# A change to a kernel

A Trainium2 kernel in Tile. Each change is traced through the code before it is run; then its result is given, and at the end why.

## The inputs

From the reference program:

~~~python
D_MODEL = 1024
BATCH = 1
SEQ = 1024
DEPTH = 2
GRID_W = 64
CTX_LEN = 256
HD = 64
D_A = D_MODEL // 2
D_B = D_MODEL - D_A
H_A = D_A // (2 * HD)
H_B = D_B // HD
QBLK = 128
WIN_R = 8
WIN_C = 16
ROPE_THETA = 10000.0
D_RNN = D_MODEL
N_RG_BLOCKS = 8
RG_BW = D_RNN // N_RG_BLOCKS
RG_C = 8.0
CONV_RNN = 4
D_FF = ((8 * D_MODEL // 3 + 127) // 128) * 128
CONV_FFN = 3
N_EVEN = (DEPTH + 1) // 2
N_ODD = DEPTH // 2
DEEPNORM_ALPHA = (2 * DEPTH) ** 0.25
DEEPNORM_BETA = (8 * DEPTH) ** -0.25
NORM_EPS = 1e-5
kernel_name = 'hybrid_diffattn_natten_rglru_dit'
_drawn_inputs = setup_inputs
def setup_inputs(seed: int = 0) -> dict:
    key = jax.random.key(seed)
    keys = list(jax.random.split(key, 40))
    f32 = jnp.float32
    def nrm(shape, scale):
        return jax.random.normal(keys.pop(), shape, f32) * scale
    u = jax.random.uniform(keys.pop(), (N_ODD, 2, D_RNN), f32, 0.81, 0.998)
    s = u ** (1.0 / RG_C)
    beta = DEEPNORM_BETA
    return {
        'x': nrm((BATCH, SEQ, D_MODEL), 1.0),
        'c': nrm((BATCH, D_MODEL), 1.0),
        'ctx': nrm((BATCH, CTX_LEN, D_MODEL), 1.0),
        'c_ctx': nrm((D_MODEL,), 1.0),
        'ada_w': nrm((DEPTH, D_MODEL, 6 * D_MODEL), 0.5 * D_MODEL ** -0.5),
        'ada_b': nrm((DEPTH, 6 * D_MODEL), 0.01),
        'ln1_g': 1.0 + nrm((DEPTH, D_MODEL), 0.02),
        'ln1_b': nrm((DEPTH, D_MODEL), 0.02),
        'ln2_g': 1.0 + nrm((DEPTH, D_MODEL), 0.02),
        'ln2_b': nrm((DEPTH, D_MODEL), 0.02),
        'ffn_w_up': nrm((DEPTH, D_MODEL, 2 * D_FF), D_MODEL ** -0.5),
        'ffn_conv_w': nrm((DEPTH, CONV_FFN, 2 * D_FF), CONV_FFN ** -0.5),
        'ffn_conv_b': nrm((DEPTH, 2 * D_FF), 0.01),
        'ffn_w_down': nrm((DEPTH, D_FF, D_MODEL), beta * D_FF ** -0.5),
        'att_w_in': nrm((N_EVEN, D_MODEL, 3 * (D_A + D_B)), D_MODEL ** -0.5),
        'att_w_out': nrm((N_EVEN, D_A + D_B, D_MODEL), beta * (D_A + D_B) ** -0.5),
        'diff_lq1': nrm((N_EVEN, HD), 0.1),
        'diff_lk1': nrm((N_EVEN, HD), 0.1),
        'diff_lq2': nrm((N_EVEN, HD), 0.1),
        'diff_lk2': nrm((N_EVEN, HD), 0.1),
        'diff_subln_g': 1.0 + nrm((N_EVEN, 2 * HD), 0.02),
        'na_rpb': nrm((N_EVEN, H_B, 2 * WIN_R - 1, 2 * WIN_C - 1), 0.02),
        'rnn_w_in': nrm((N_ODD, D_MODEL, 2 * D_RNN), D_MODEL ** -0.5),
        'rnn_conv_w': nrm((N_ODD, CONV_RNN, D_RNN), CONV_RNN ** -0.5),
        'rnn_conv_b': nrm((N_ODD, D_RNN), 0.01),
        'rg_a_param': jnp.log(s) - jnp.log1p(-s),
        'rg_wa': nrm((N_ODD, 2, N_RG_BLOCKS, RG_BW, RG_BW), RG_BW ** -0.5),
        'rg_ba': nrm((N_ODD, 2, N_RG_BLOCKS, RG_BW), 0.01),
        'rg_wx': nrm((N_ODD, 2, N_RG_BLOCKS, RG_BW, RG_BW), RG_BW ** -0.5),
        'rg_bx': nrm((N_ODD, 2, N_RG_BLOCKS, RG_BW), 0.01),
        'rnn_w_out': nrm((N_ODD, D_RNN, D_MODEL), beta * D_RNN ** -0.5),
    }
def setup_inputs(seed=0):
    import zlib
    import numpy as np
    out = dict(_drawn_inputs(seed))
    spreads = {}
    factors = {'ctx': 3.754,
     'ada_b': 5.01,
     'ffn_conv_b': 34.593,
     'diff_lq1': 8.0,
     'diff_lk1': 8.0,
     'diff_lq2': 8.0,
     'diff_lk2': 8.0,
     'diff_subln_g': 52.436,
     'na_rpb': 64.0,
     'rnn_conv_b': 8.0,
     'rg_ba': 64.0,
     'rg_bx': 64.0}
    for name, (base, spread) in spreads.items():
        noise = np.random.default_rng([zlib.crc32(name.encode()), seed]).standard_normal(out[name].shape)
        drawn = base * np.exp(spread * noise) if base else spread * noise
        out[name] = jnp.asarray(drawn.astype(out[name].dtype))
    for name, factor in factors.items():
        out[name] = (out[name] * factor).astype(out[name].dtype)
    return out
~~~

## The kernel

This version passes the check below. Parts that the changes do not touch are left out, as marked.

~~~python
from contextlib import ExitStack
import numpy as np
import concourse.bass as bass
import concourse.tile as tile
from concourse import mybir
F32 = mybir.dt.float32
F32R = mybir.dt.float32r
AF = mybir.ActivationFunctionType
ALU = mybir.AluOpType
AX = mybir.AxisListType
PSUM = bass.MemoryType.PSUM
DRAM = bass.MemoryType.DRAM
P = 128
D = 1024
KD = D // P
TL = 1024
TC = 256
T = TL + TC
NT = T // P
NTL = TL // P
GW = 64
DFF = 2816
KF = DFF // P
ALPHA = float(np.float32((2 * 2) ** 0.25))
EPS = 1e-5
LAM0 = 0.8 - 0.6
NEG = -1e30
CHUNKS = ((0, 512), (512, 512), (1024, 256))
LCHUNKS = CHUNKS[:2]
# ... lines 30 to 33 left out
C_RC = C_FC + 352
C_RG = C_RC + 40
# ... lines 36 to 52 stand in the diff
        return es.enter_context(self.tc.tile_pool(name=name, bufs=bufs, space=space, reuse_waits="tile"))
    def ld(self, out, in_):
        return self.nc.sync.dma_start(out=out, in_=in_)
# ... lines 56 to 69 stand in the diff
        mm(out, a[0], b[1], start=False, stop=False)
        mm(out, a[1], b[0], start=False, stop=last)
    def bcast_row(self, tile_, row):
        self.ld(tile_, row.to_broadcast([P, row.shape[-1]]))
    def setup(self):
        nc, c, a = self.nc, self.const, self.a
        self.ident = c.tile([P, P], F32, name="ident")
        self.ld(self.ident, a["ident"])
        self.cv = c.tile([P, C_END], F32, name="cv")
        self.ld(self.cv, a["cv"])
        self.sel = c.tile([5, 2 + 2 * P], F32, name="sel")
# ... lines 81 to 83 left out
        self.modc = [c.tile([P, 6, KD, 2], F32, name=f"modc{l}") for l in range(2)]
# ... lines 85 to 88 left out
        self.s4 = c.tile([P, KD, 4], F32R, name="s4")
# ... lines 90 to 93 left out
    def lnv(self, l, which):
        return self.cv[:, C_LN + (l * 4 + which) * 8:C_LN + (l * 4 + which) * 8 + 8]
    def fold(self, i, l_ln, ln, l_mod, sh, sc):
        nc = self.nc
        g = self.lnv(l_ln, ln).unsqueeze(2).to_broadcast([P, KD, 2])
        b = self.lnv(l_ln, ln + 1).unsqueeze(2).to_broadcast([P, KD, 2])
        m = self.modc[l_mod]
# ... lines 101 to 237 stand in the diff
            lp = pool.tile([P, 2, 64], F32, name="lp")
            nc.vector.tensor_mul(lp, lq[:, 0:2], lq[:, 2:4])
            ls = pool.tile([P, 2], F32, name="ls")
            nc.vector.tensor_reduce(ls, lp, axis=AX.X, op=ALU.add)
# ... lines 242 to 246 left out
            self.bcast_row(gv, a["subln"])
            nc.vector.tensor_scalar_mul(gv, gv, 1.0 - LAM0)
# ... lines 249 to 263 stand in the diff
                    else:
# ... lines 265 to 271 stand in the diff
                rr = pool.tile([P, 2], F32, name="rr", tag="rr", bufs=4)
                nc.vector.reciprocal(rr, ss)
                cf = pool.tile([P, 1], F32, name="cf", tag="cf", bufs=4)
                nc.vector.scalar_tensor_tensor(cf, ss[:, 0:1], rr[:, 1:2], nlam,
                                               op0=ALU.mult, op1=ALU.mult)
                p0, p1 = pr
                nc.vector.scalar_tensor_tensor(p0[:, :n], p1[:, :n], cf, p0[:, :n],
                                               op0=ALU.mult, op1=ALU.add)
                return p0, rr
            def back(h, b, p0, rr):
                v = heads[h][1]
                nk, kb0 = (NT, 0) if b < NTL else (2, NTL)
                wT = pool.tile([P, NT, P], F32, name="wT", tag="wT", bufs=2)
                for g0 in range(0, nk, 4):
                    gn = min(4, nk - g0)
                    pt = ps_t.tile([P, 4, P], F32, name="pt", tag="pt")
# ... lines 288 to 291 left out
                po = ps_t.tile([P, 4, P], F32, name="pt", tag="pt")[:, 0]
# ... lines 293 to 310 left out
    def turn_out(self, pool, psum, o, blk):
        nc = self.nc
        st = pool.tile([P, NT, P], F32, name="st", tag="st", bufs=1)
        for g0 in range(0, NT, 4):
            gn = min(4, NT - g0)
            ot = psum.tile([P, 4, P], F32, name="pt", tag="pt")
            for i in range(gn):
                nc.tensor.transpose(ot[:, i], o[:, g0 + i], self.ident)
            nc.scalar.copy(st[:, g0:g0 + gn], ot[:, :gn])
        self.ld(self.att_s[blk], st.rearrange("p t c -> p (t c)"))
    def pipeline(self, items, front, back, lag):
        got = {}
        for i in range(len(items) + lag):
            if i < len(items):
# ... lines 325 to 355 stand in the diff
            def front(pr, j, m):
                if j == 0 and m == 0:
                    load(pr)
                parts, _, bt, bi = heads[pr]
                kr0, nr = window(j)
                c0 = 768 - nr * GW
                ps = ps_s.tile([P, 1024], F32, name="ps", tag="ps")
                if nr:
                    n1 = 512 - c0
# ... lines 365 to 367 left out
                if nr:
                    b_ = bi[m] if nr == 9 else bt[m][:, kr0 - 2 * j + 7:kr0 - 2 * j + 7 + nr]
# ... lines 370 to 377 left out
            def back(pr, j, m, p, ss):
# ... lines 379 to 381 left out
                    outs["po"] = ps_o.tile([P, P], F32, name="po", tag="po")
# ... lines 383 to 392 left out
                for grp in ([blks] if blks else []) + [ctxb]:
                    pt = ps_t.tile([P, 4, P], F32, name="pt", tag="pt")
# ... lines 395 to 402 left out
                hs = slice(m * 64, m * 64 + 64)
# ... lines 404 to 407 left out
                if m == 1 and j == NT - 1:
                    self.turn_out(pool, ps_t, o, 4 + pr)
            self.pipeline([(pr, j, m) for pr in range(4) for j in range(NT) for m in range(2)],
                          front, back, LAG_N)
    def gates(self, pool, psum, l, which, n):
        nc = self.nc
        rows = pool.tile([5, D], F32, name="g_rows")
        self.ld(rows, self.gate_s[l, which])
        out = []
# ... lines 417 to 423 stand in the diff
            out.append(g)
        return out
    def ln_vecs(self, pool, l, which):
        out = []
        for i in range(2):
            t_ = pool.tile([P, D], F32, name=f"lnv{i}")
# ... lines 430 to 436 stand in the diff
            nc.vector.bn_stats(st[:, i], y[:, i * 512:i * 512 + 512])
        mv = pool.tile([P, nc.vector.BN_AGGR_DIM], F32, name="mv", tag="mv", bufs=2)
        nc.vector.bn_aggr(mv, st)
        rs = pool.tile([P, 1], F32, name="rs", tag="rs", bufs=2)
        nc.gpsimd.tensor_scalar_add(rs, mv[:, 1:2], EPS)
        nc.gpsimd.tensor_tensor(rs, rs, self.mhalf, op=ALU.pow)
        nc.vector.tensor_scalar(y, y, mv[:, 0:1], rs, op0=ALU.subtract, op1=ALU.mult)
        if x_out is not None:
            xn = pool.tile([P, D], F32, name="xn", tag="xn", bufs=2)
# ... lines 446 to 452 stand in the diff
            for g in range(2):
                pt = psum.tile([P, 4, P], F32, name="pt", tag="pt")
                for i in range(4):
                    k = g * 4 + i
                    nc.tensor.transpose(pt[:, i], y[:, k * P:(k + 1) * P], self.ident)
                for i in range(4):
                    k = g * 4 + i
                    if i % 2:
                        nc.scalar.activation(m[:, k], pt[:, i], AF.Identity, scale=A[:, k, s:s + 1],
                                             bias=B[:, k, s:s + 1])
# ... lines 463 to 510 stand in the diff
                    for t0, t1 in spans:
                        nc.vector.scalar_tensor_tensor(c[:, t0 + 1:t1], u[:, t0:t1 - 1], cvw[:, 0:1],
                                                       c[:, t0 + 1:t1], op0=ALU.mult, op1=ALU.add)
                        nc.vector.scalar_tensor_tensor(c[:, t0:t1 - 1], u[:, t0 + 1:t1], cvw[:, 2:3],
                                                       c[:, t0:t1 - 1], op0=ALU.mult, op1=ALU.add)
                    cs.append(c)
                g = pool.tile([P, n], F32, name="g", tag="g", bufs=2)
# ... lines 518 to 572 stand in the diff
            nc.vector.tensor_scalar_mul(z, ap, -1.0)
# ... lines 574 to 585 left out
            nc.vector.scalar_tensor_tensor(z, ac, 2.0, z, op0=ALU.mult, op1=ALU.add)
            nc.vector.tensor_scalar_mul(pcf, z, 8.0)
# ... lines 588 to 597 stand in the diff
                for t0, t1 in ((0, TL), (TL, T)):
                    for tap, sh in ((0, -2), (1, -1), (3, 1)):
                        lo, hi = max(t0, t0 - sh), min(t1, t1 - sh)
                        nc.vector.scalar_tensor_tensor(x[:, lo:hi], px[:, lo + sh:hi + sh],
                                                       rc[:, tap:tap + 1], x[:, lo:hi],
# ... lines 603 to 611 stand in the diff
                        pg = ps_g.tile([P, T], F32, name="pg", tag="pg")
                        for c0, cn in CHUNKS:
                            self.mm3(pg[:, c0:c0 + cn], (gh[:, 2 * d + ty], gl[:, 2 * d + ty]),
                                     (xh[:, c0:c0 + cn], xl[:, c0:c0 + cn]))
                        s_ = big(f"{tag}{d}", 1)
                        col = C_RG + bc + d * 8 + n
                        nc.scalar.activation(s_, pg, AF.Sigmoid, bias=self.cv[:, col:col + 1])
                        lst.append(s_)
                aa, tm, rr = [], [], []
                for d in range(2):
                    i = d * 8 + n
                    t_ = big("tm", 2)
# ... lines 624 to 630 left out
                for d in range(2):
# ... lines 632 to 635 left out
                    if d == 0:
                        scan(r[:, TL:T], sa[d][:, TL:T], sx[d][:, TL:T], 0.0,
                             op0=ALU.mult, op1=ALU.add)
                        scan(r[:, :TL], sa[d][:, :TL], sx[d][:, :TL], r[:, T - 1:T],
                             op0=ALU.mult, op1=ALU.add)
                    else:
                        rev = lambda ap_, t0, t1: ap_[:, t0:t1][:, ::-1]
                        scan(rev(r, TL, T), rev(sa[d], TL, T), rev(sx[d], TL, T), 0.0,
                             op0=ALU.mult, op1=ALU.add)
                        scan(rev(r, 0, TL), rev(sa[d], 0, TL), rev(sx[d], 0, TL), r[:, TL:TL + 1],
                             op0=ALU.mult, op1=ALU.add)
# ... lines 647 to 669 stand in the diff
def _chan(v):
    v = v.reshape(-1, v.shape[-1] // P, P)
    return v.reshape(-1, P).T
def _layout(inp):
# ... lines 674 to 678 left out
    o["xT"] = np.ascontiguousarray(x.T.reshape(KD, P, T).transpose(1, 0, 2))
    cc = np.stack([f["c"][0], f["c_ctx"]], -1)
    o["cc"] = np.ascontiguousarray(cc.reshape(KD, P, 2).transpose(1, 0, 2))
    aw = f["ada_w"].reshape(2, KD, P, 12, 512)
    o["ada_w"] = np.ascontiguousarray(aw.transpose(0, 3, 1, 2, 4))
    o["ada_b"] = np.ascontiguousarray(f["ada_b"].reshape(2, 12, 512))
    w = f["att_w_in"][0]
    qk = np.concatenate([w[:, 0:1024], w[:, 1536:2560]], 1)
# ... lines 687 to 697 stand in the diff
    ln = np.stack([np.stack([f["ln1_g"][l], f["ln1_b"][l], f["ln2_g"][l], f["ln2_b"][l]])
                   for l in range(2)])
    o["lnv"] = np.ascontiguousarray(ln.reshape(8, D))
    fc = np.concatenate([f["ffn_conv_w"], f["ffn_conv_b"][:, None]], 1)
    fc = fc.reshape(2, 4, 44, P).transpose(0, 2, 1, 3).reshape(2 * 44 * 4, P).T
    rc = np.concatenate([f["rnn_conv_w"][0], f["rnn_conv_b"]], 0)
    rc = rc.reshape(5, KD, P).transpose(1, 0, 2).reshape(40, P).T
    rgp = np.concatenate([_chan(f["rg_a_param"][0]), f["rg_ba"][0].reshape(16, P).T,
# ... lines 706 to 715 left out
    c0 = np.clip(np.arange(GW) - 8, 0, GW - 16)[:, None]
    cm = np.where((ck >= c0) & (ck < c0 + 16), 0.0, NEG).astype(np.float32)
    o["colmask"] = np.ascontiguousarray(np.concatenate([cm, cm], 0))
    o["ident"] = np.eye(P, dtype=np.float32)
    sel = np.zeros((5, 2 + 2 * P), np.float32)
# ... lines 721 to 725 left out
    t_ = np.arange(TL)
# ... lines 727 to 731 left out
    o["cos"] = np.ascontiguousarray(np.tile(np.cos(ang), (2, 1)))
    o["sin"] = np.ascontiguousarray(np.tile(np.sin(ang) * sign, (2, 1)))
# ... lines 734 to 748 left out
~~~

## The check

Each version is built for the chip and then run in the instruction-level simulator with its race detector on. The run must end, and the outputs must be finite and agree with the reference within bounds. A version can fail by a data race, a semaphore race, a deadlock, NaN or inf, wrong values, a read of memory that it has not written, or a refusal by the build. The simulator fills memory that was never written with NaN and refuses most reads of bytes that still belong to an earlier tile. Tile gives a tile its slot at its first write; tiles of one tag take their slots in the order in which the code first writes them, while other ready work may be reordered; a deadlock over slots is found when the kernel is built.

## Change 1, to the kernel above

~~~diff
--- before.py
+++ after.py
@@ -36,17 +36,15 @@
 C_END = C_RG + 48
 class Kernel:
     def __init__(self, nc, tc, es, a):
-        self.nc, self.tc, self.a = nc, tc, a
-        self.const = es.enter_context(tc.tile_pool(name="const", bufs=1))
-        self.dram = es.enter_context(tc.tile_pool(name="dram", bufs=1, space=DRAM))
-        d = self.dram
+        self.nc, self.tc, self.a, self.es = nc, tc, a, es
+        self.const = self.pool(es, "const", 1)
+        self.ring = self.pool(es, "ring", 3)
+        d = es.enter_context(tc.tile_pool(name="dram", bufs=1, space=DRAM))
         self.qk_s = [d.tile([P, T], F32, name=f"qk_s{i}", tag=f"qk_s{i}") for i in range(16)]
         self.v_s = d.tile([NT, P, D], F32, name="v_s", tag="v_s")
         self.att_s = d.tile([KD, P, T], F32, name="att_s", tag="att_s")
         self.g_s = d.tile([KF, P, T], F32, name="g_s", tag="g_s")
-        self.h_s = [d.tile([NT, P, KD, P], F32, name=f"h_s{i}", tag=f"h_s{i}") for i in range(3)]
         self.x_s = [d.tile([NT, P, D], F32, name=f"x_s{i}", tag=f"x_s{i}") for i in range(3)]
-        self.y_s = d.tile([NT, P, 512], F32, name="y_s", tag="y_s")
         self.r_s = d.tile([KD, P, TL], F32, name="r_s", tag="r_s")
         self.gate_s = d.tile([2, 2, 5, D], F32, name="gate_s", tag="gate_s")
     def pool(self, es, name, bufs, space=bass.MemoryType.SB):
@@ -56,14 +54,15 @@
     def split(self, raw, h, l, sub=None):
         self.nc.scalar.copy(h, raw)
         (sub or self.nc.vector).tensor_sub(l, raw, h.bitcast(F32))
-    def load_split(self, pool, src, shape, tag, rbufs, bufs, sub=None, rtag=None):
-        rtag = rtag or tag + "r"
-        raw = pool.tile(shape, F32, name=rtag, tag=rtag, bufs=rbufs)
+    def load_split(self, pool, src, shape, tag, rbufs, bufs, sub=None):
+        raw = pool.tile(shape, F32, name=tag + "r", tag=tag + "r", bufs=rbufs)
         h = pool.tile(shape, F32R, name=tag + "h", tag=tag + "h", bufs=bufs)
         l = pool.tile(shape, F32R, name=tag + "l", tag=tag + "l", bufs=bufs)
         self.ld(raw, src)
         self.split(raw, h, l, sub)
         return h, l
+    def weight(self, src, shape=(P, KD, P)):
+        return self.load_split(self.ring, src, list(shape), "w", 3, 3, self.nc.gpsimd)
     def mm3(self, out, a, b, first=True, last=True):
         mm = self.nc.tensor.matmul
         mm(out, a[0], b[0], start=first, stop=False)
@@ -101,137 +100,137 @@
         nc.vector.tensor_mul(self.modA[i], m[:, sc], g)
         nc.vector.tensor_mul(self.modB[i], m[:, sc], b)
         nc.vector.tensor_add(self.modB[i], self.modB[i], m[:, sh])
-    def ada_chunk(self, pool, psum, l, ch):
+    def ada(self, pool, psum, l, parts, halves=None):
         nc = self.nc
-        po = psum.tile([P, 512], F32, name="ada_po", tag="ada")
+        jobs = [(p, h) for h in range(2) for p in parts] if halves else [(p, None) for p in parts]
+        for part, hf in jobs:
+            hs = (0, 1) if hf is None else (hf,)
+            n = len(hs)
+            po = [psum.tile([P, 512], F32, name="ada_po", tag="ada") for _ in hs]
+            for k in range(KD):
+                src = self.a["ada_w"][l, 2 * part + hs[0]:2 * part + hs[0] + n, k]
+                w = self.weight(src.rearrange("c p n -> p c n"), (P, n, 512))
+                for i in range(n):
+                    for j in range(2):
+                        nc.tensor.matmul(po[i][0:4], self.s4[:, k], w[j][:, i],
+                                         start=k == 0 and j == 0, stop=k == KD - 1 and j == 1)
+            for i, half in enumerate(hs):
+                rows = pool.tile([5, 512], F32, name="ada_rows", tag="ada_rows", bufs=2)
+                self.ld(rows[4:5], self.a["ada_b"][l, 2 * part + half:2 * part + half + 1])
+                nc.scalar.copy(rows[0:4], po[i][0:4])
+                if part in (2, 5):
+                    self.ld(self.gate_s[l, part // 3, :, half * 512:half * 512 + 512], rows)
+                    continue
+                pc = psum.tile([P, 512], F32, name="ada_po", tag="ada")
+                for j in range(4):
+                    nc.tensor.matmul(pc[:, 2 * j:2 * j + 2], rows[:, j * P:(j + 1) * P],
+                                     self.sel[:, 0:2], start=True, stop=True)
+                dst = self.modc[l][:, part, half * 4:half * 4 + 4].rearrange("p a b -> p (a b)")
+                if part in (1, 4):
+                    nc.vector.tensor_scalar_add(dst, pc[:, 0:8], 1.0)
+                else:
+                    nc.vector.tensor_copy(dst, pc[:, 0:8])
+    def alloc_h(self, es):
+        pool = self.pool(es, "h", 1)
+        self.hh = pool.tile([P, KD, T], F32R, name="hh")
+        self.hl = pool.tile([P, KD, T], F32R, name="hl")
+    def block(self, out, w, c0, cn):
         for k in range(KD):
-            wh, wl = self.load_split(pool, self.a["ada_w"][l, ch, k], [P, 512], "adaw", 4, 2)
-            nc.tensor.matmul(po[0:4], self.s4[:, k], wh, start=k == 0, stop=False)
-            nc.tensor.matmul(po[0:4], self.s4[:, k], wl, start=False, stop=k == KD - 1)
-        rows = pool.tile([5, 512], F32, name="ada_rows", tag="ada_rows", bufs=2)
-        self.ld(rows[4:5], self.a["ada_b"][l, ch:ch + 1])
-        nc.scalar.copy(rows[0:4], po[0:4])
-        part, half = ch // 2, ch % 2
-        if part in (2, 5):
-            self.ld(self.gate_s[l, part // 3, :, half * 512:half * 512 + 512], rows)
-            return
-        pc = psum.tile([P, 512], F32, name="ada_pc", tag="ada")
-        for j in range(4):
-            nc.tensor.matmul(pc[:, 2 * j:2 * j + 2], rows[:, j * P:(j + 1) * P],
-                             self.sel[:, 0:2], start=True, stop=True)
-        dst = self.modc[l][:, part, half * 4:half * 4 + 4].rearrange("p a b -> p (a b)")
-        if part in (1, 4):
-            nc.vector.tensor_scalar_add(dst, pc[:, 0:8], 1.0)
-        else:
-            nc.vector.tensor_copy(dst, pc[:, 0:8])
-    def alloc_h(self, pool):
-        hh = pool.tile([P, KD, T], F32R, name="hh")
-        hl = pool.tile([P, KD, T], F32R, name="hl")
-        return hh, hl
-    def load_h(self, pool, hh, hl, src, n=NT):
-        for t in range(n):
-            raw = pool.tile([P, KD, P], F32, name="h_raw", tag="h_raw", bufs=3)
-            self.ld(raw, src[t])
-            sl = slice(t * P, (t + 1) * P)
-            self.split(raw, hh[:, :, sl], hl[:, :, sl])
-    def block(self, out, wh, wl, hh, hl, chunks):
-        for c0, cn in chunks:
-            for k in range(KD):
-                self.mm3(out[:, c0:c0 + cn], (wh[:, k], wl[:, k]),
-                         (hh[:, k, c0:c0 + cn], hl[:, k, c0:c0 + cn]),
-                         first=k == 0, last=k == KD - 1)
+            self.mm3(out, (w[0][:, k], w[1][:, k]),
+                     (self.hh[:, k, c0:c0 + cn], self.hl[:, k, c0:c0 + cn]), k == 0, k == KD - 1)
     def qkv(self):
         nc, a = self.nc, self.a
         with ExitStack() as es:
             pool = self.pool(es, "qkv", 1)
-            mmp = self.pool(es, "qkv_ps", 3, PSUM)
-            adp = self.pool(es, "ada_ps", 2, PSUM)
-            for ch in range(4):
-                self.ada_chunk(pool, adp, 0, ch)
-            hh, hl = self.alloc_h(pool)
-            m = self.modc[0]
-            for k in range(KD):
-                xr = pool.tile([P, T], F32, name="x_raw", tag="x_raw", bufs=2)
-                self.ld(xr, a["xT"][:, k])
-                for s, (t0, t1) in enumerate(((0, TL), (TL, T))):
-                    nc.vector.tensor_scalar(xr[:, t0:t1], xr[:, t0:t1], m[:, 1, k, s:s + 1],
-                                            m[:, 0, k, s:s + 1], op0=ALU.mult, op1=ALU.add)
-                self.split(xr, hh[:, k], hl[:, k])
-            cos = pool.tile([P, TL], F32, name="cos")
-            sin = pool.tile([P, TL], F32, name="sin")
-            self.ld(cos, a["cos"])
-            self.ld(sin, a["sin"])
-            rest = [(0, ch) for ch in range(4, 12)] + [(1, ch) for ch in range(12)]
-            def some_ada(n):
-                for _ in range(n):
-                    if rest:
-                        self.ada_chunk(pool, adp, *rest.pop(0))
-            shuf = [(i + 16) % 32 for i in range(32)]
-            for i in (0, 4, 8, 12, 1, 5, 9, 13, 2, 6, 10, 14, 3, 7, 11, 15):
-                wh, wl = self.load_split(pool, a["w_qk"][i], [P, KD, P], "w", 2, 2, nc.gpsimd)
-                q = pool.tile([P, T], F32, name="q", tag="q", bufs=2)
-                scale = 0.125 if i // 4 in (0, 2) else 1.0
-                for c0, cn in CHUNKS:
-                    ps = mmp.tile([P, 512], F32, name="mm", tag="mm", bufs=5)
+            mmp = self.pool(es, "qkv_ps", 4, PSUM)
+            adp = self.pool(es, "ada_ps", 1, PSUM)
+            hh, hl, m = self.hh, self.hl, self.modc[0]
+            self.ada(pool, adp, 0, (0, 1), True)
+            with ExitStack() as es1:
+                vp = self.pool(es1, "vproj", 1)
+                for k in range(KD):
+                    for s, (t0, t1) in enumerate(((0, TL), (TL, T))):
+                        xr = self.ring.tile([P, t1 - t0], F32, name="x_raw", tag="wr")
+                        self.ld(xr, a["xT"][:, k, t0:t1])
+                        nc.vector.tensor_scalar(xr, xr, m[:, 1, k, s:s + 1], m[:, 0, k, s:s + 1],
+                                                op0=ALU.mult, op1=ALU.add)
+                        self.split(xr, hh[:, k, t0:t1], hl[:, k, t0:t1])
+                for half in range(2):
+                    wv = []
                     for k in range(KD):
-                        self.mm3(ps[:, :cn], (wh[:, k], wl[:, k]),
-                                 (hh[:, k, c0:c0 + cn], hl[:, k, c0:c0 + cn]), k == 0, k == KD - 1)
-                    nc.scalar.mul(q[:, c0:c0 + cn], ps[:, :cn], scale)
-                if i < 8:
-                    rot = pool.tile([P, TL], F32, name="rot", tag="rot")
-                    nc.vector.stream_shuffle(rot, q[:, :TL], shuf)
-                    nc.vector.tensor_mul(rot, rot, sin)
-                    nc.gpsimd.tensor_mul(q[:, :TL], q[:, :TL], cos)
-                    nc.vector.tensor_add(q[:, :TL], q[:, :TL], rot)
-                self.ld(self.qk_s[i], q)
-                some_ada(1)
-            for half in range(2):
-                wv = [self.load_split(pool, a["w_v"][half, k], [P, 512], f"wv{k}", 4, 1, nc.gpsimd, "wvr")
-                      for k in range(KD)]
-                for t in range(NT):
-                    ps = mmp.tile([P, 512], F32, name="mm", tag="mm", bufs=5)
-                    for k in range(KD):
+                        raw = self.ring.tile([P, 512], F32, name="wvr", tag="wr")
+                        h = vp.tile([P, 512], F32R, name="wvh", tag=f"wvh{k}")
+                        lo = vp.tile([P, 512], F32R, name="wvl", tag=f"wvl{k}")
+                        self.ld(raw, a["w_v"][half, k])
+                        self.split(raw, h, lo, nc.gpsimd)
+                        wv.append((h, lo))
+                    for t in range(NT):
+                        ps = mmp.tile([P, 512], F32, name="mm", tag="mm")
                         sl = slice(t * P, (t + 1) * P)
-                        self.mm3(ps, (hh[:, k, sl], hl[:, k, sl]), wv[k], k == 0, k == KD - 1)
-                    v = pool.tile([P, 512], F32, name="v", tag="v", bufs=2)
-                    nc.scalar.copy(v, ps)
-                    self.ld(self.v_s[t, :, half * 512:half * 512 + 512], v)
-                some_ada(2)
-            some_ada(len(rest))
+                        for k in range(KD):
+                            self.mm3(ps, (hh[:, k, sl], hl[:, k, sl]), wv[k], k == 0, k == KD - 1)
+                        v = vp.tile([P, 512], F32, name="v", tag="v", bufs=2)
+                        nc.scalar.copy(v, ps)
+                        self.ld(self.v_s[t, :, half * 512:half * 512 + 512], v)
+            with ExitStack() as es1:
+                qp = self.pool(es1, "qkproj", 1)
+                cos = qp.tile([P, TL], F32, name="cos")
+                sin = qp.tile([P, TL], F32, name="sin")
+                self.ld(cos, a["cos"])
+                self.ld(sin, a["sin"])
+                shuf = [(i + 16) % 32 for i in range(32)]
+                for n, i in enumerate((0, 4, 1, 5, 2, 6, 3, 7, 8, 12, 9, 13, 10, 14, 11, 15)):
+                    w = self.weight(a["w_qk"][i])
+                    q = qp.tile([P, T], F32, name="q", tag="q", bufs=2)
+                    scale = 0.125 if i // 4 in (0, 2) else 1.0
+                    for c0, cn in CHUNKS:
+                        ps = mmp.tile([P, 512], F32, name="mm", tag="mm")
+                        self.block(ps[:, :cn], w, c0, cn)
+                        nc.scalar.mul(q[:, c0:c0 + cn], ps[:, :cn], scale)
+                    if i < 8:
+                        rot = qp.tile([P, TL], F32, name="rot", tag="rot")
+                        nc.vector.stream_shuffle(rot, q[:, :TL], shuf)
+                        nc.vector.tensor_mul(rot, rot, sin)
+                        nc.gpsimd.tensor_mul(q[:, :TL], q[:, :TL], cos)
+                        nc.vector.tensor_add(q[:, :TL], q[:, :TL], rot)
+                    self.ld(self.qk_s[i], q)
+                    if n in (3, 6, 9):
+                        self.ada(pool, adp, 0, (1 + n // 3,))
             self.fold(0, 0, 0, 0, 3, 4)
-            self.fold(1, 0, 2, 1, 0, 1)
-            self.fold(2, 1, 0, 1, 3, 4)
-    def qk_parts(self, pool, iq, ik, m):
+    def heads(self, n):
         nc = self.nc
-        rows = slice(m * 64, m * 64 + 64)
-        qr = pool.tile([P, T], F32, name="qr", tag="qr", bufs=2)
-        kr = pool.tile([P, T], F32, name="kr", tag="kr", bufs=2)
-        for t_, i in ((qr, iq), (kr, ik)):
-            self.ld(t_[0:64], self.qk_s[i][rows])
-            self.ld(t_[64:128], self.qk_s[i][rows])
-        qs = pool.tile([P, T], F32R, name="qs", tag=f"qs{m}", bufs=2)
-        kh = pool.tile([P, T], F32R, name="kh", tag=f"kh{m}", bufs=2)
-        kl = pool.tile([P, T], F32R, name="kl", tag=f"kl{m}", bufs=2)
-        nc.vector.tensor_copy(qs, qr)
-        nc.gpsimd.tensor_sub(qs[64:128], qr[64:128], qs[64:128].bitcast(F32))
-        nc.vector.tensor_copy(kh, kr)
-        nc.gpsimd.tensor_sub(kl, kr, kh.bitcast(F32))
-        return qs, kh, kl
-    def load_v(self, pool, hb):
-        v = pool.tile([P, NT, P], F32, name="v", tag="v", bufs=2)
-        self.ld(v, self.v_s[:, :, hb * P:(hb + 1) * P].rearrange("t p e -> p t e"))
-        return v
+        pool = self.sets[n % 2]
+        iq, ik = (n, 4 + n) if n < 4 else (4 + n, 8 + n)
+        parts = []
+        for m in range(2):
+            rows = slice(m * 64, m * 64 + 64)
+            qr = pool.tile([P, T], F32, name="qr", tag="qr")
+            kr = pool.tile([P, T], F32, name="kr", tag="kr")
+            for t_, i in ((qr, iq), (kr, ik)):
+                self.ld(t_[0:64], self.qk_s[i][rows])
+                self.ld(t_[64:128], self.qk_s[i][rows])
+            qs = pool.tile([P, T], F32R, name="qs", tag=f"qs{m}")
+            kh = pool.tile([P, T], F32R, name="kh", tag=f"kh{m}")
+            kl = pool.tile([P, T], F32R, name="kl", tag=f"kl{m}")
+            nc.vector.tensor_copy(qs, qr)
+            nc.gpsimd.tensor_sub(qs[64:128], qr[64:128], qs[64:128].bitcast(F32))
+            nc.vector.tensor_copy(kh, kr)
+            nc.gpsimd.tensor_sub(kl, kr, kh.bitcast(F32))
+            parts.append((qs, kh, kl))
+        v = pool.tile([P, NT, P], F32, name="v", tag="v")
+        self.ld(v, self.v_s[:, :, n * P:(n + 1) * P].rearrange("t p e -> p t e"))
+        return parts, v
     def scores(self, out, parts, tq, k0, n):
         qs, kh, kl = parts
         mm = self.nc.tensor.matmul
         q = qs[:, tq:tq + P]
         mm(out, q, kh[:, k0:k0 + n], start=True, stop=False)
         mm(out, q, kl[:, k0:k0 + n], start=False, stop=True)
-    def diff_attention(self):
+    def diff_attention(self, ps_s0):
         nc, a = self.nc, self.a
         with ExitStack() as es:
             pool = self.pool(es, "datt", 1)
-            ps_s = self.pool(es, "d_s", 1, PSUM)
+            ps_s = (ps_s0, self.pool(es, "d_s1", 1, PSUM))
             ps_t = self.pool(es, "d_t", 2, PSUM)
             lq = pool.tile([P, 4, 64], F32, name="lq")
             self.ld(lq, a["lqk"].unsqueeze(0).to_broadcast([P, 4, 64]))
@@ -249,15 +248,14 @@
             heads, outs = {}, {}
             def front(h, b):
                 if b == 0:
-                    heads[h] = ([self.qk_parts(pool, h, 4 + h, m) for m in range(2)],
-                                self.load_v(pool, h))
+                    heads[h] = self.heads(h)
                 parts = heads[h][0]
                 n = T if b < NTL else TC
                 nm = pool.tile([P, 2], F32, name="nm", tag="nm", bufs=4)
                 ss = pool.tile([P, 2], F32, name="ss", tag="ss", bufs=4)
                 pr = []
                 for m in range(2):
-                    ps = ps_s.tile([P, T], F32, name="ps", tag=f"ps{m}")
+                    ps = ps_s[m].tile([P, T], F32, name="ps", tag="ps")
                     if b < NTL:
                         for c0, cn in CHUNKS:
                             self.scores(ps[:, c0:c0 + cn], parts[m], b * P, c0, cn)
@@ -265,7 +263,7 @@
                         self.scores(ps[:, :TC], parts[m], b * P, TL, TC)
                     nc.vector.tensor_reduce(nm[:, m:m + 1], ps[:, :n], axis=AX.X, op=ALU.max,
                                             negate=True)
-                    p = pool.tile([P, T], F32, name="p", tag=f"p{m}", bufs=3)
+                    p = pool.tile([P, T], F32, name="p", tag=f"p{m}", bufs=2)
                     nc.scalar.activation(p[:, :n], ps[:, :n], AF.Exp, bias=nm[:, m:m + 1],
                                          accum_out=ss[:, m:m + 1])
                     pr.append(p)
@@ -325,31 +323,31 @@
                 got[i] = front(*items[i])
             if i >= lag:
                 back(*items[i - lag], *got.pop(i - lag))
-    def nat_attention(self):
+    def nat_attention(self, bpool):
         nc, a = self.nc, self.a
         with ExitStack() as es:
             pool = self.pool(es, "natt", 1)
             ps_s = self.pool(es, "n_s", 2, PSUM)
             ps_t = self.pool(es, "n_t", 3, PSUM)
             ps_o = self.pool(es, "n_o", 1, PSUM)
-            cm = pool.tile([P, GW], F32, name="cm")
+            cm = bpool.tile([P, GW], F32, name="cm")
             self.ld(cm, a["colmask"])
             heads = {}
             outs = {}
             def load(pr):
-                parts = [self.qk_parts(pool, 8 + pr, 12 + pr, m) for m in range(2)]
+                parts, v = self.heads(4 + pr)
                 bt, bi = [], []
                 for m in range(2):
-                    b_ = pool.tile([P, 15, GW], F32, name="bt", tag=f"bt{m}", bufs=2)
+                    b_ = bpool.tile([P, 15, GW], F32, name="bt", tag=f"bt{m}", bufs=2)
                     self.ld(b_, a["rpb"][2 * pr + m])
                     nc.gpsimd.tensor_add(b_, b_, cm.unsqueeze(1).to_broadcast([P, 15, GW]))
-                    i_ = pool.tile([P, 9, GW], F32, name="bi", tag=f"bi{m}", bufs=2)
+                    i_ = bpool.tile([P, 9, GW], F32, name="bi", tag=f"bi{m}", bufs=2)
                     nc.vector.tensor_copy(i_, b_[:, 3:12])
                     nc.gpsimd.tensor_scalar_add(i_[0:64, 8], i_[0:64, 8], NEG)
                     nc.gpsimd.tensor_scalar_add(i_[64:128, 0], i_[64:128, 0], NEG)
                     bt.append(b_)
                     bi.append(i_)
-                heads[pr] = parts, self.load_v(pool, 4 + pr), bt, bi
+                heads[pr] = parts, v, bt, bi
             def window(j):
                 kr0 = min(max(2 * j - 4, 0), 8)
                 return kr0, (9 if 2 <= j <= 5 else 8) if j < NTL else 0
@@ -417,7 +415,7 @@
         for s in range(n):
             g = pool.tile([P, D], F32, name=f"g{s}")
             for half in range(2):
-                ps = psum.tile([P, 512], F32, name="g_ps", tag="o")
+                ps = psum.tile([P, 512], F32, name="g_ps", tag="pt")
                 nc.tensor.matmul(ps, self.sel[:, 2 + s * P:2 + (s + 1) * P],
                                  rows[:, half * 512:half * 512 + 512], start=True, stop=True)
                 nc.scalar.copy(g[:, half * 512:half * 512 + 512], ps)
@@ -430,7 +428,7 @@
             self.bcast_row(t_, self.a["lnv"][l * 4 + which * 2 + i:l * 4 + which * 2 + i + 1])
             out.append(t_)
         return out
-    def ln_tile(self, pool, psum, y, t, gb, x_out, fold, h_out):
+    def ln_tile(self, pool, psum, y, t, gb, x_out, fold):
         nc = self.nc
         st = pool.tile([P, 2, nc.vector.BN_STATS_DIM], F32, name="st", tag="st", bufs=2)
         for i in range(2):
@@ -446,7 +444,7 @@
             nc.gpsimd.tensor_mul(xn, y, gb[0])
             nc.gpsimd.tensor_add(xn, xn, gb[1])
             self.ld(x_out, xn)
-        if h_out is not None:
+        if fold is not None:
             s = 0 if t < NTL else 1
             A, B = self.modA[fold], self.modB[fold]
             m = pool.tile([P, KD, P], F32, name="m", tag="m", bufs=2)
@@ -463,48 +461,66 @@
                     else:
                         nc.vector.tensor_scalar(m[:, k], pt[:, i], A[:, k, s:s + 1],
                                                 B[:, k, s:s + 1], op0=ALU.mult, op1=ALU.add)
-            self.ld(h_out, m)
-    def mix_out(self, src, w, nt, l, x_in, x_out, fold, h_out):
+            sl = slice(t * P, (t + 1) * P)
+            self.split(m, self.hh[:, :, sl], self.hl[:, :, sl])
+    def proj_ln(self, src, w, nk, l, which, nt, x_in, x_out, nx, fold, sizes):
         nc = self.nc
         with ExitStack() as es:
-            pool = self.pool(es, "mo", 1)
-            ps_o = self.pool(es, "mo_o", 4, PSUM)
-            ps_t = self.pool(es, "mo_t", 4, PSUM)
-            wo = [self.load_split(pool, w[:, k], [P, D], f"wo{k}", 2, 1, nc.gpsimd, "wor") for k in range(KD)]
-            gt = self.gates(pool, ps_o, l, 0, 1 + (nt > NTL))
-            gb = self.ln_vecs(pool, l, 0)
-            for t in range(nt):
-                ah, al = self.load_split(pool, src[:, :, t * P:(t + 1) * P].rearrange("k p t -> p k t"),
-                                         [P, KD, P], "at", 2, 2)
-                x = pool.tile([P, D], F32, name="x", tag="x", bufs=2)
-                self.ld(x, x_in[t])
-                y = pool.tile([P, D], F32, name="y", tag="y", bufs=2)
-                for half in range(2):
+            pool = self.pool(es, "pj", 1)
+            ps_o = self.pool(es, "pj_o", 7, PSUM)
+            ps_t = self.pool(es, "pj_t", 1, PSUM)
+            units = [(t, half) for t in range(nt) for half in range(2)]
+            gt = gb = None
+            ys = {}
+            for size in sizes:
+                group, units = units[:size], units[size:]
+                t0, t1 = group[0][0], group[-1][0] + 1
+                n = (t1 - t0) * P
+                acc = [ps_o.tile([P, 512], F32, name="o", tag="o") for _ in group]
+                for k in range(nk):
+                    wh, wl = self.weight(w[k], (P, D))
+                    ar = pool.tile([P, 512], F32, name="ar", tag="ar", bufs=3)
+                    ah = pool.tile([P, 512], F32R, name="ah", tag="ah", bufs=3)
+                    al = pool.tile([P, 512], F32R, name="al", tag="al", bufs=3)
+                    self.ld(ar[:, :n], src[k, :, t0 * P:t1 * P])
+                    self.split(ar[:, :n], ah[:, :n], al[:, :n])
+                    for (t, half), o in zip(group, acc):
+                        ts = slice((t - t0) * P, (t - t0 + 1) * P)
+                        hs = slice(half * 512, half * 512 + 512)
+                        self.mm3(o, (ah[:, ts], al[:, ts]), (wh[:, hs], wl[:, hs]),
+                                 k == 0, k == nk - 1)
+                if gt is None:
+                    gt = self.gates(pool, ps_t, l, which, 1 + (nt > NTL))
+                    gb = self.ln_vecs(pool, l, which)
+                for (t, half), o in zip(group, acc):
                     hs = slice(half * 512, half * 512 + 512)
-                    ps = ps_o.tile([P, 512], F32, name="o", tag="o")
-                    for k in range(KD):
-                        self.mm3(ps, (ah[:, k], al[:, k]), (wo[k][0][:, hs], wo[k][1][:, hs]),
-                                 k == 0, k == KD - 1)
-                    nc.vector.tensor_mul(y[:, hs], ps, gt[t >= NTL][:, hs])
-                nc.vector.scalar_tensor_tensor(y, x, ALPHA, y, op0=ALU.mult, op1=ALU.add)
-                self.ln_tile(pool, ps_t, y, t, gb, x_out[t], fold, h_out[t])
-    def ffn_up(self, l, src, nt):
+                    if half == 0:
+                        ys[t] = pool.tile([P, D], F32, name="y", tag="y", bufs=3)
+                    y = ys[t]
+                    nc.vector.tensor_mul(y[:, hs], o, gt[t >= NTL][:, hs])
+                    if half == 1:
+                        x = pool.tile([P, D], F32, name="x", tag="x", bufs=2)
+                        self.ld(x, x_in[t])
+                        nc.vector.scalar_tensor_tensor(y, x, ALPHA, y, op0=ALU.mult, op1=ALU.add)
+                        self.ln_tile(pool, ps_t, ys.pop(t), t, gb, x_out[t] if t < nx else None, fold)
+    def ffn_up(self, l, nt, ada=()):
         nc, a = self.nc, self.a
         n = nt * P
         chunks = CHUNKS if n > TL else LCHUNKS
         spans = ((0, TL), (TL, T)) if n > TL else ((0, TL),)
+        ada = list(ada)
         with ExitStack() as es:
             pool = self.pool(es, "up", 1)
             psum = self.pool(es, "up_ps", 2, PSUM)
-            hh, hl = self.alloc_h(pool)
-            self.load_h(pool, hh, hl, src, nt)
+            adp = self.pool(es, "up_ada", 2, PSUM) if ada else None
             for j in range(KF):
                 cs = []
                 for part in range(2):
                     jb = part * KF + j
-                    wh, wl = self.load_split(pool, a["w_up"][l, jb], [P, KD, P], "w", 3, 2, nc.gpsimd)
+                    w = self.weight(a["w_up"][l, jb])
                     u = psum.tile([P, n], F32, name="u", tag="u")
-                    self.block(u, wh, wl, hh, hl, chunks)
+                    for c0, cn in chunks:
+                        self.block(u[:, c0:c0 + cn], w, c0, cn)
                     cvw = self.cv[:, C_FC + (l * 44 + jb) * 4:C_FC + (l * 44 + jb) * 4 + 4]
                     c = pool.tile([P, n], F32, name="c", tag=f"c{part}", bufs=2)
                     nc.scalar.activation(c, u, AF.Identity, scale=cvw[:, 1:2], bias=cvw[:, 3:4])
@@ -518,55 +534,16 @@
                 nc.scalar.activation(g, cs[0], AF.Gelu_apprx_tanh)
                 nc.vector.tensor_mul(g, g, cs[1])
                 self.ld(self.g_s[j, :, :n], g)
-    def ffn_down(self, l, nt, x_in, x_out, nx, fold, h_out):
-        nc, a = self.nc, self.a
-        KH = KF // 2
-        with ExitStack() as es:
-            pool = self.pool(es, "dn", 1)
-            ps_o = self.pool(es, "dn_o", 4, PSUM)
-            ps_t = self.pool(es, "dn_t", 4, PSUM)
-            gt = self.gates(pool, ps_o, l, 1, 1 + (nt > NTL))
-            gb = self.ln_vecs(pool, l, 1)
-            for half in range(2):
-                hs = slice(half * 512, half * 512 + 512)
-                wd = []
-                for k in range(KF):
-                    raw = pool.tile([P, 512], F32, name="wdr", tag="wdr", bufs=4)
-                    h = pool.tile([P, 512], F32R, name="wdh", tag=f"wdh{k}")
-                    lo = pool.tile([P, 512], F32R, name="wdl", tag=f"wdl{k}")
-                    self.ld(raw, a["w_dn"][l, half, k])
-                    self.split(raw, h, lo, nc.gpsimd)
-                    wd.append((h, lo))
-                for t in range(nt):
-                    ps = ps_o.tile([P, 512], F32, name="o", tag="o")
-                    for q in range(2):
-                        gh, gl = self.load_split(
-                            pool, self.g_s[q * KH:(q + 1) * KH, :, t * P:(t + 1) * P].rearrange(
-                                "k p t -> p k t"), [P, KH, P], "gt", 2, 2)
-                        for k in range(KH):
-                            kk = q * KH + k
-                            self.mm3(ps, (gh[:, k], gl[:, k]), wd[kk], kk == 0, kk == KF - 1)
-                    x = pool.tile([P, 512], F32, name="x", tag="x", bufs=2)
-                    self.ld(x, x_in[t, :, hs])
-                    y = pool.tile([P, D], F32, name="y", tag="y", bufs=2)
-                    nc.vector.tensor_mul(y[:, hs], ps, gt[t >= NTL][:, hs])
-                    nc.vector.scalar_tensor_tensor(y[:, hs], x, ALPHA, y[:, hs],
-                                                   op0=ALU.mult, op1=ALU.add)
-                    if half == 0:
-                        self.ld(self.y_s[t], y[:, hs])
-                    else:
-                        self.ld(y[:, 0:512], self.y_s[t])
-                        self.ln_tile(pool, ps_t, y, t, gb, x_out[t] if t < nx else None, fold,
-                                     h_out[t] if h_out is not None else None)
-    def rnn(self, src):
+                if ada and j % 2 == 1:
+                    l_, p_ = ada.pop(0)
+                    self.ada(pool, adp, l_, (p_,))
+    def rnn(self):
         nc, a = self.nc, self.a
         with ExitStack() as es:
             pool = self.pool(es, "rnn", 1)
             ps_x = self.pool(es, "r_x", 1, PSUM)
             ps_y = self.pool(es, "r_y", 1, PSUM)
             ps_g = self.pool(es, "r_g", 1, PSUM)
-            hh, hl = self.alloc_h(pool)
-            self.load_h(pool, hh, hl, src)
             ap = self.cv[:, C_RG:C_RG + 16]
             t16 = lambda n: pool.tile([P, 16], F32, name=n)
             z, e, s, q, ac, cf, pcf = (t16(n) for n in ("z", "e", "s", "q", "ac", "cf", "pcf"))
@@ -588,10 +565,11 @@
             nc.vector.tensor_scalar_mul(cf, z, -8.0)
             big = lambda tag, bufs=1, w=T, dt=F32: pool.tile([P, w], dt, name=tag, tag=tag, bufs=bufs)
             for n in range(KD):
-                wh, wl = self.load_split(pool, a["w_ri"][8 + n], [P, KD, P], "w", 2, 2, nc.gpsimd)
+                w = self.weight(a["w_ri"][8 + n])
                 gh, gl = self.load_split(pool, a["w_rg"][n], [P, 4, P], "wg", 1, 2, nc.gpsimd)
                 px = ps_x.tile([P, T], F32, name="px", tag="px")
-                self.block(px, wh, wl, hh, hl, CHUNKS)
+                for c0, cn in CHUNKS:
+                    self.block(px[:, c0:c0 + cn], w, c0, cn)
                 rc = self.cv[:, C_RC + n * 5:C_RC + n * 5 + 5]
                 x = big("x", 2)
                 nc.scalar.activation(x, px, AF.Identity, scale=rc[:, 2:3], bias=rc[:, 4:5])
@@ -603,9 +581,10 @@
                                                        op0=ALU.mult, op1=ALU.add)
                 xh, xl = big("xh", 1, T, F32R), big("xl", 1, T, F32R)
                 self.split(x, xh, xl)
-                wh, wl = self.load_split(pool, a["w_ri"][n], [P, KD, P], "w", 2, 2, nc.gpsimd)
+                w = self.weight(a["w_ri"][n])
                 py = ps_y.tile([P, TL], F32, name="py", tag="py")
-                self.block(py, wh, wl, hh, hl, LCHUNKS)
+                for c0, cn in LCHUNKS:
+                    self.block(py[:, c0:c0 + cn], w, c0, cn)
                 sa, sx = [], []
                 for d in range(2):
                     for ty, lst, tag, bc in ((0, sa, "sa", 16), (1, sx, "sx", 32)):
@@ -647,23 +626,35 @@
                     rr.append(r)
                 yg = big("yg", 1, TL)
                 nc.scalar.activation(yg, py, AF.Gelu_apprx_tanh)
-                ro = big("ro", 1, TL)
-                nc.gpsimd.tensor_add(ro, rr[0][:, :TL], rr[1][:, :TL])
+                ro = rr[0][:, :TL]
+                nc.gpsimd.tensor_add(ro, ro, rr[1][:, :TL])
                 nc.vector.tensor_mul(ro, ro, yg)
                 self.ld(self.r_s[n], ro)
     def run(self):
         a = self.a
         self.setup()
-        self.qkv()
-        self.diff_attention()
-        self.nat_attention()
-        self.mix_out(self.att_s, a["w_ao"], NT, 0, a["x"], self.x_s[0], 0, self.h_s[0])
-        self.ffn_up(0, self.h_s[0], NT)
-        self.ffn_down(0, NT, self.x_s[0], self.x_s[1], NTL, 1, self.h_s[1])
-        self.rnn(self.h_s[1])
-        self.mix_out(self.r_s, a["w_ro"], NTL, 1, self.x_s[1], self.x_s[2], 2, self.h_s[2])
-        self.ffn_up(1, self.h_s[2], NTL)
-        self.ffn_down(1, NTL, self.x_s[2], a["out"], NTL, None, None)
+        with ExitStack() as es:
+            set0 = self.pool(es, "set0", 1)
+            esp = ExitStack()
+            ps0 = self.pool(esp, "d_s0", 1, PSUM)
+            with ExitStack() as es1:
+                self.alloc_h(es1)
+                self.qkv()
+            bpool = self.pool(es, "bias", 1)
+            self.sets = (set0, self.pool(es, "set1", 1))
+            self.diff_attention(ps0)
+            esp.close()
+            self.nat_attention(bpool)
+        self.alloc_h(self.es)
+        self.proj_ln(self.att_s, a["w_ao"], KD, 0, 0, NT, a["x"], self.x_s[0], NT, 0, (7, 7, 6))
+        self.ffn_up(0, NT, [(0, 5)] + [(1, p) for p in range(6)])
+        self.fold(1, 0, 2, 1, 0, 1)
+        self.fold(2, 1, 0, 1, 3, 4)
+        self.proj_ln(self.g_s, a["w_dn"][0], KF, 0, 1, NT, self.x_s[0], self.x_s[1], NTL, 1, (7, 7, 6))
+        self.rnn()
+        self.proj_ln(self.r_s, a["w_ro"], KD, 1, 0, NTL, self.x_s[1], self.x_s[2], NTL, 2, (6, 6, 4))
+        self.ffn_up(1, NTL)
+        self.proj_ln(self.g_s, a["w_dn"][1], KF, 1, 1, NTL, self.x_s[2], a["out"], NTL, None, (6, 6, 4))
 def _blocks(w, n):
     k, c = w.shape
     return np.ascontiguousarray(w.reshape(k // P, P, c // n, n).transpose(2, 1, 0, 3))
@@ -687,11 +678,10 @@
     o["w_qk"] = _blocks(qk, P)
     wv = np.stack([w[:, 1024:1536], w[:, 2560:3072]], 0)
     o["w_v"] = np.ascontiguousarray(wv.reshape(2, KD, P, 512))
-    o["w_ao"] = np.ascontiguousarray(f["att_w_out"][0].reshape(KD, P, D).transpose(1, 0, 2))
-    o["w_ro"] = np.ascontiguousarray(f["rnn_w_out"][0].reshape(KD, P, D).transpose(1, 0, 2))
+    o["w_ao"] = np.ascontiguousarray(f["att_w_out"][0].reshape(KD, P, D))
+    o["w_ro"] = np.ascontiguousarray(f["rnn_w_out"][0].reshape(KD, P, D))
     o["w_up"] = np.stack([_blocks(f["ffn_w_up"][l], P) for l in range(2)])
-    o["w_dn"] = np.ascontiguousarray(
-        f["ffn_w_down"].reshape(2, KF, P, 2, 512).transpose(0, 3, 1, 2, 4))
+    o["w_dn"] = np.ascontiguousarray(f["ffn_w_down"].reshape(2, KF, P, D))
     o["w_ri"] = _blocks(f["rnn_w_in"][0], P)
     rg = np.stack([f["rg_wa"][0], f["rg_wx"][0]], 1)
     o["w_rg"] = np.ascontiguousarray(rg.reshape(4, KD, P, P).transpose(1, 2, 0, 3))
~~~

### Trace

1. Hunks in order.
 - `__init__`: `ring` pool with bufs=3; `h_s` and `y_s` dropped from DRAM.
 - `load_split` loses `rtag`; new `weight` uses ring tags `wr`, `wh`, `wl`, 3 slots each.
 - `ada` replaces `ada_chunk`: PSUM tag `ada`, one or two `po` tiles per job, then `pc` on the same tag.
 - `alloc_h`/`block`: `self.hh`, `self.hl`, [P, 8, 1280] F32R.
 - `qkv`: `qkv_ps` 4, `ada_ps` 1; V projection before QK; `ada` calls at n = 3, 6, 9.
 - `heads`: tiles from `self.sets[n % 2]`.
 - `diff_attention`: scores from two PSUM pools, `p` bufs 3 to 2. `nat_attention`: bias tiles from `bpool`.
 - `gates`: tag `pt`. `ln_tile` splits `m` into `hh`/`hl`.
 - `proj_ln` replaces `mix_out` and `ffn_down`: 7 banks `o`, 1 bank `pt`.
 - `ffn_up`: optional `up_ada` with 2 banks. `rnn`: shared `hh`/`hl`, `ro` in place. `run` and the host layout follow.

2. PSUM totals. A [P, 1280] F32 tile takes 5120 bytes, hence 3 banks. In `qkv`: `d_s0` 3 + `mm` 4 + `ada` 1 = 8. In `diff_attention`: 3 + 3 + 2 = 8. In `proj_ln`: 7 + 1 = 8. In `ffn_up(0)`: `u` 2 × 3, `up_ada` 2, total 8. In `rnn`: 3 + 2 + 3 = 8. All equal the eight banks that the Trainium skill's PSUM page gives.

3. SBUF at the V projection, in bytes: `set0` has nine tiles of 5120 = 46080; ring 9 × 4096 = 36864; `hh` and `hl` 81920; `ada_rows` 2 × 2048 = 4096; `vproj` 16 × 2048 + 2 × 2048 = 36864. The sum is 205824 against about 208 KiB, leaving about 7,000 for const. Printed const tiles: `ident` 512, `cv` 504 × 4 = 2016 (taking `C_FC` as 64, behind 8 × 8 norm columns), `sel` 1032, `modc` 768, `s4` 128, and `modA`/`modB` about 384: near 4.8 KiB. Some const lines are left out, so the total is not closed exactly, but the printed part fits.

4. First call: `self.ada(pool, adp, 0, (0, 1), True)`. Here `halves` is True, so jobs are (0,0), (1,0), (0,1), (1,1). `hs = (hf,)` and n = 1, so `po` is one tile. At k=0 the slice is `ada_w[0, 0:1, 0]`, viewed as [P, 1, 512]; the weight is 2048 bytes in a 4096-byte slot. The eight k steps accumulate into one bank, start only at k=0, j=0. `nc.scalar.copy(rows[0:4], po[i][0:4])` is the last read of `po`. Then `pc` is first written, into the only `ada` slot, after that copy. The next job's `po` waits for the vector read of `pc`. This call completes with one slot.

5. V projection. `wvr` shares tag `wr` with 3 slots; each raw is read only by its own split, so it frees promptly. The 16 `wvh{k}`/`wvl{k}` tiles each have a slot; half 1 waits for the last token tile of half 0. `mm` has 4 banks and each is freed by the scalar copy. Closed.

6. QK loop, first trips: n=0, i=0. `weight(a["w_qk"][0])` takes ring slots; `q` is written in three chunks; `self.block` reads `w` completely before the next weight needs its slot. n=1 and n=2 are the same. At n=3 (i=5), after `self.ld(self.qk_s[i], q)`, the branch `if n in (3, 6, 9): self.ada(pool, adp, 0, (1 + n // 3,))` runs with part 2.

7. That call leaves `halves=None`. So `jobs = [(2, None)]`, `hs = (0, 1)`, n = 2, and `po = [psum.tile(... tag="ada") for _ in hs]` makes two tiles. The pool is `adp = self.pool(es, "ada_ps", 1, PSUM)`, and no `bufs=` stands on the tile call. Can two live tiles of this tag exist with one slot? By hand:
 - k=0, i=0: the matmul with `w[0][:, 0]` writes `po[0]` and takes the slot; j=1 adds `w[1][:, 0]`.
 - k=0, i=1: the matmul into `po[1]` is its first write and needs a slot of `ada`.
 - The slot goes back only when every accessor of `po[0]` is done. Those include the matmuls of k=1 to 7 and `nc.scalar.copy(rows[0:4], po[0][0:4])`, which stands after the whole k loop.

8. Could the reordering of ready work rescue it, by finishing `po[0]` first and then starting `po[1]`? The `po[0]` matmuls at k need `wh`/`wl` of that k. Each pair is also read by the `po[1]` matmuls of the same k, through `w[j][:, i]` with i=1. The ring has 3 slots per tag. Weights of k=0, 1, 2 can be resident, once earlier QK weights are done. Weight k=3 needs the slot of k=0, which is not free until `po[1]` at k=0 has run. `po[1]` at k=0 needs the `ada` slot, held by `po[0]`, whose k=3 to 7 matmuls need weight k=3 and later. The cycle is: `po[1]` first write → release of `po[0]` → `po[0]` matmul at k=3 → weight 3 slot → `po[1]` matmul at k=0. No order of issue breaks it.

9. Is another bank available to `po[1]`? The tag is confined to its pool, and step 2 shows `d_s0` and `mm` take the other seven. `ffn_up` calls `ada` the same way but from `up_ada` with 2 slots: there both `po` tiles live at once, and `pc` takes the slot of `po[0]` after its copy. That use completes; the `qkv` use does not.

10. `proj_ln`, sizes (7, 7, 6), 20 units. Group 1 covers (0,0)..(3,0), t0=0, t1=4, n=512. Group 2 covers (3,1)..(6,1), t0=3, t1=7, n=512. Group 3 covers (7,0)..(9,1), n=384. `ar` holds 512 columns, so bounds hold. `ys[3]` is written in half 0 by group 1 and half 1 by group 2, within 3 `y` slots. The seven `o` tiles have seven slots. Sizes (6, 6, 4) give 16 units over 8 tiles. Closed.

11. `ln_tile` overwriting `hh`/`hl` after `ffn_up` or `rnn` read them: same tile objects, so the dependency tracking orders the write behind the reads. At `fold` 1, modulation for layer 1 is filled by the seven `ada` calls at j = 1, 3, ..., 13 before `self.fold(1, ...)`. For fold 0, parts 3 and 4 come from n=6 and n=9. The gate rows of part 2 would come from n=3, the blocked call.

12. Remaining: `ro = rr[0][:, :TL]` adds in place elementwise with both operands in SBUF, which GpSimd may touch. `w_ao`, `w_ro` and `w_dn` are re-laid as [k, P, D], matching `w[k]`. `esp.close()` frees the PSUM pool after `diff_attention`; how the builder takes a close out of order with SBUF pools is not printed.

13. Weighing. The riskiest places are the tight SBUF sum, which fits on printed lines, and the `ada` call at n=3. The latter blocks on every schedule: two interleaved accumulators on one slot, with a 3-deep weight ring preventing the first from finishing. The forecast is a slot deadlock found when the kernel is built.

Verdict before the run: it deadlocks (chance of passing: 3 in 100).

### Result

The version deadlocked.

~~~text
DeadlockException: Deadlock detected!
Tile ada_rows_1982 (needed by I-1983, InstDMACopy from kernel.py::53) is waiting for a slot of tag 'ada_rows' (without tag= or offset=, a tile's tag is its name) of pool 'qkv' (bufs=2); all of that tag's slots are held by ada_rows_1619, ada_rows_1623.
Tile v_4069 (needed by I-4070, InstDMACopy from kernel.py::53) is waiting for a slot of tag 'v' (without tag= or offset=, a tile's tag is its name) of pool 'set0' (bufs=1); all of that tag's slots are held by v_2941.
Tile ada_po_1538 (needed by I-1547, InstMatmult from kernel.py::115) is waiting for a slot of tag 'ada' of pool 'ada_ps' (bufs=1); all of that tag's slots are held by ada_po_1537.
Tile wh_1570 (needed by I-1573, InstTensorCopy from kernel.py::55) is waiting for a slot of tag 'wh' (without tag= or offset=, a tile's tag is its name) of pool 'ring' (bufs=3); all of that tag's slots are held by wh_1540, wh_1550, wh_1560.
Tile ps_2972 (needed by I-2973, InstMatmult from kernel.py::227) is waiting for a slot of tag 'ps' (without tag= or offset=, a tile's tag is its name) of pool 'd_s0' (bufs=1); all of that tag's slots are held by ps_2945.
Tile wr_1599 (needed by I-1602, InstDMACopy from kernel.py::53) is waiting for a slot of tag 'wr' (without tag= or offset=, a tile's tag is its name) of pool 'ring' (bufs=3); all of that tag's slots are held by wr_1569, wr_1579, wr_1589.
If the tiles on a line above must be live at the same time, raise bufs= for their tag or give some of them another tag.
  line 734, in kernel: with tile.TileContext(nc, schedule_with_timeline_sim=True) as tc:
~~~

## Trying a fix

Steps 7 and 8 found it: ada_po_1538 waits on ada_po_1537, sole slot of 'ada_ps', while wh_1540, wh_1550 and wh_1560 fill the ring. The repair must leave one accumulator live; PSUM is full, so the call takes the half-by-half form of step 4.

~~~diff
--- before.py
+++ after.py
@@ -196,5 +196,5 @@
                     self.ld(self.qk_s[i], q)
                     if n in (3, 6, 9):
-                        self.ada(pool, adp, 0, (1 + n // 3,))
+                        self.ada(pool, adp, 0, (1 + n // 3,), True)
             self.fold(0, 0, 0, 0, 3, 4)
     def heads(self, n):
~~~

Each job now has one `po` tile, whose eight weight pairs are read only by it, so the three ring slots turn over and the `ada` slot passes on to `pc` or the next half. Parts 2, 3 and 4 keep their values. PSUM and SBUF totals stay unchanged; `ffn_up` keeps two slots for its pair. The remaining risk lies in later phases and left-out lines, which the deadlock could have hidden. Chance of passing: 86 in 100.

The patched version passed the check.

The run confirms that a single live accumulator per job removes the deadlock, and that the later phases hid no second fault for the check; it was not made on a chip, and no hunk was tested alone. The patch cures the fault for the check. It gives up the paired-half weight load at n = 3, 6 and 9: in each of these calls sixteen loads of one half each replace eight of two. That one accumulator "must" be left live says too much: the weight ring could turn over with both tiles live as well, if `ada_ps` had two slots and `qkv_ps` three, again eight banks; that form was not run. `ffn_up` keeps the pair and needs no mending.

## Why change 1 failed

The rule comes from the message and the stated slot behaviour: tiles that are live at the same time need a slot each. Before the change, `ada_chunk` ran one `ada_po`, from a pool `ada_ps` of two slots, to its end, and each of its weight pairs was read by that accumulator alone. With one accumulator per call, its weights could be released k by k. In the new two-tile form each pair is released only after both accumulators have read it. That can happen in `ffn_up`, where `up_ada` has two slots, but not in `qkv`, where `ada_ps` has one.

On a chip. The build stops while the instructions are being ordered, so no program exists and nothing reaches a chip.

The trace in hindsight. The forecast was right, and steps 7 and 8 decided it. Step 11 says that layer 1 "is filled by the seven `ada` calls"; the list is `[(0, 5)] + [(1, p) for p in range(6)]`, so six calls serve layer 1 and the first, at j = 1, serves layer 0.

Step 3 rested on left-out const lines and assumed the column count behind `cv`. Its doubt, and that of step 12 over `esp.close()`, are settled for the check by the patched version, which passed with both unchanged. Step 9 called the two-tile use in `ffn_up` sound, and the patched version keeps it.

To carry over. When a change makes a loop fill several PSUM accumulators in turn, count the tiles live at once against bufs= of their tag at every call site. Also check whether the ring of shared operands is shorter than the loop, because then one accumulator cannot be finished first.
